# A change to a kernel

A Trainium2 kernel in Tile. Each change is traced through the code before it is run; then its result is given, and at the end why.

## The inputs

From the reference program:

~~~python
D_MODEL = 1024
BATCH = 1
SEQ = 1024
DEPTH = 1
DA_HEADS = 8
DA_HEAD_DIM = 64
DA_V_DIM = 2 * DA_HEAD_DIM
DA_QK_WIDTH = 2 * DA_HEADS * DA_HEAD_DIM
DA_WIDTH = DA_HEADS * DA_V_DIM
GLA_HEADS = 4
GLA_K_DIM = 128
GLA_V_DIM = 256
GLA_QK_WIDTH = GLA_HEADS * GLA_K_DIM
GLA_WIDTH = GLA_HEADS * GLA_V_DIM
GLA_GATE_RANK = 16
GLA_GATE_NORMALIZER = 16.0
GLA_CHUNK = 64
MIX_WIDTH = DA_WIDTH + GLA_WIDTH
Q_BLOCK = 128
NORM_EPS = 1e-6
IN_SPLITS = (DA_QK_WIDTH, DA_QK_WIDTH, DA_WIDTH, DA_WIDTH,
             GLA_QK_WIDTH, GLA_QK_WIDTH, GLA_WIDTH, GLA_WIDTH, GLA_GATE_RANK)
IN_WIDTH = sum(IN_SPLITS)
kernel_name = "hymba_diffattn_gla_sandwich"
_drawn_inputs = setup_inputs
def setup_inputs(seed: int = 0) -> dict:
    key = jax.random.key(seed)
    ks = jax.random.split(key, 14)
    f32 = jnp.float32
    L = DEPTH
    return {
        "x": jax.random.normal(ks[0], (BATCH, SEQ, D_MODEL), f32),
        "pre_norm_g": 1.0 + 0.02 * jax.random.normal(ks[1], (L, D_MODEL), f32),
        "post_norm_g": 1.0 + 0.02 * jax.random.normal(ks[2], (L, D_MODEL), f32),
        "w_in": jax.random.normal(ks[3], (L, D_MODEL, IN_WIDTH), f32) * D_MODEL ** -0.5,
        "w_gk_up": jax.random.normal(ks[4], (L, GLA_GATE_RANK, GLA_QK_WIDTH), f32) * GLA_GATE_RANK ** -0.5,
        "b_gk": 0.01 * jax.random.normal(ks[5], (L, GLA_QK_WIDTH), f32),
        "lambda_q1": 0.1 * jax.random.normal(ks[6], (L, DA_HEAD_DIM), f32),
        "lambda_k1": 0.1 * jax.random.normal(ks[7], (L, DA_HEAD_DIM), f32),
        "lambda_q2": 0.1 * jax.random.normal(ks[8], (L, DA_HEAD_DIM), f32),
        "lambda_k2": 0.1 * jax.random.normal(ks[9], (L, DA_HEAD_DIM), f32),
        "attn_subln_g": 1.0 + 0.02 * jax.random.normal(ks[10], (L, DA_V_DIM), f32),
        "gla_norm_g": 1.0 + 0.02 * jax.random.normal(ks[11], (L, GLA_V_DIM), f32),
        "w_out": jax.random.normal(ks[12], (L, MIX_WIDTH, D_MODEL), f32) * MIX_WIDTH ** -0.5,
    }
def setup_inputs(seed=0):
    import zlib
    import numpy as np
    out = dict(_drawn_inputs(seed))
    spreads = {}
    factors = {'post_norm_g': 3.944,
     'b_gk': 8.0,
     'lambda_q1': 4.685,
     'lambda_k2': 8.0,
     'attn_subln_g': 5.6,
     'gla_norm_g': 5.111}
    for name, (base, spread) in spreads.items():
        noise = np.random.default_rng([zlib.crc32(name.encode()), seed]).standard_normal(out[name].shape)
        drawn = base * np.exp(spread * noise) if base else spread * noise
        out[name] = __import__('jax').numpy.asarray(drawn.astype(out[name].dtype))
    for name, factor in factors.items():
        out[name] = (out[name] * factor).astype(out[name].dtype)
    return out
~~~

## The kernel

This version passes the check below.

~~~python
from contextlib import ExitStack
import concourse.bass as bass
import concourse.tile as tile
from concourse import mybir
from concourse.masks import make_identity
from concourse._compat import with_exitstack
F32 = mybir.dt.float32
F32R = mybir.dt.float32r
AF = mybir.ActivationFunctionType
ALU = mybir.AluOpType
PSUM = bass.MemoryType.PSUM
P = 128
S = 1024
D = 1024
NT = S // P
KT = D // P
HB = 4
DA_HEADS = 8
GLA_HEADS = 4
EPS = 1e-6
BIG = 1e30
LAM_INIT = 0.2
QA, KA, VA, GA, QB, KB, VB, GB, GKL = 0, 1024, 2048, 3072, 4096, 4608, 5120, 6144, 7168
GK_RANK = 16
QSCALE = 128.0 ** -0.5
@with_exitstack
def hymba_kernel(
    ctx: ExitStack,
    tc: tile.TileContext,
    x: bass.AP,
    pre_norm_g: bass.AP,
    post_norm_g: bass.AP,
    w_in: bass.AP,
    w_gk_up: bass.AP,
    b_gk: bass.AP,
    lambda_q1: bass.AP,
    lambda_k1: bass.AP,
    lambda_q2: bass.AP,
    lambda_k2: bass.AP,
    attn_subln_g: bass.AP,
    gla_norm_g: bass.AP,
    w_out: bass.AP,
    out: bass.AP,
):
    nc = tc.nc
    act, dve, pool, pe, sp = nc.scalar, nc.vector, nc.gpsimd, nc.tensor, nc.sync
    def fp(t):
        return t.bitcast(F32)
    def cols(half):
        return slice(half * 512, half * 512 + 512)
    const = ctx.enter_context(tc.tile_pool(name="const", bufs=1))
    pre_g = const.tile([P, KT], F32, name="pre_g")
    ident = const.tile([P, P], F32, name="ident")
    make_identity(nc, ident)
    eps_t = const.tile([P, 1], F32, name="eps_t")
    pool.memset(eps_t, EPS)
    ones = const.tile([P, P], F32R, name="ones")
    pool.memset(fp(ones), 1.0)
    NZ = 512
    maskt = const.tile([P, NZ + P], F32, name="maskt")
    pool.memset(maskt, 0.0)
    pool.affine_select(
        maskt[:, NZ:], maskt[:, NZ:], [[-1, P]], ALU.is_ge, BIG, base=0, channel_multiplier=1
    )
    act.preload_act_table_set("natural_log_exp_and_others")
    dsteps = [const.tile([P, NT], F32, name=f"dstep{g}") for g in range(GLA_HEADS)]
    bgk = const.tile([P, GLA_HEADS], F32, name="bgk")
    sub_g = const.tile([P, 1], F32, name="sub_g")
    gla_g = const.tile([P, 2], F32, name="gla_g")
    lam = const.tile([P, 1], F32, name="lam")
    lams = const.tile([P, 2], F32, name="lams")
    qk_d = {
        n: [tc.dram_tile([2, 2, 64, S], F32, name=f"{n}{h}_d") for h in range(DA_HEADS)]
        for n in "qk"
    }
    v_d = [tc.dram_tile([2, P, NT, P], F32, name=f"v{h}_d") for h in range(DA_HEADS)]
    g_d = [tc.dram_tile([P, S], F32, name=f"g{h}_d") for h in range(DA_HEADS)]
    gq_d = [tc.dram_tile([3, P, S], F32, name=f"gq{g}_d") for g in range(GLA_HEADS)]
    gv_d = [tc.dram_tile([2, P, NT, P], F32, name=f"gv{g}_d") for g in range(GLA_HEADS)]
    gg_d = [tc.dram_tile([2, P, S], F32, name=f"gg{g}_d") for g in range(GLA_HEADS)]
    mixd = tc.dram_tile([2 * D, S], F32, name="mixd")
    yd = [[tc.dram_tile([P, 512], F32, name=f"y{st}{dh}_d") for dh in range(2)] for st in range(NT)]
    psum = ctx.enter_context(tc.tile_pool(name="psum", bufs=1, space=PSUM))
    def bank(i, shape, name):
        return psum.tile(shape, F32, tag=f"b{i}", name=name)
    def mm(*a, **k):
        tc.keep_in_program_order(pe.matmul(*a, **k))
    def tr(dst, src):
        tc.keep_in_program_order(pe.transpose(dst, src, ident))
    hpool_cm = tc.tile_pool(name="hpool", bufs=1, side="right")
    hpool = hpool_cm.__enter__()
    H = {}
    def block(n):
        if n not in H:
            H[n] = [
                hpool.tile([P, HB, 512], F32R, tag=f"{n}_{part}", name=f"{n}_{part}")
                for part in ("hi", "lo")
            ]
        return H[n]
    for n in ("h11", "h12"):
        block(n)
    ap_cm = tc.tile_pool(name="ap", bufs=1)
    ap = ap_cm.__enter__()
    def t2k(tag, bufs, name, dt=F32, shape=(P, 512)):
        return ap.tile(list(shape), dt, tag=tag, name=name, bufs=bufs)
    def t_c(name):
        return t2k("c", 4, name)
    def t_st(name, dt=F32):
        return t2k("st", 4, name, dt)
    pairs = [("VB", g, VB + 256 * g) for g in range(4)]
    pairs += [("QB", 0, QB), ("KB", 0, KB), ("GB", 0, GB), ("GB", 1, GB + 256)]
    pairs += [("QB", 2, QB + 256), ("KB", 2, KB + 256), ("GB", 2, GB + 512), ("GB", 3, GB + 768)]
    for h in range(0, DA_HEADS, 2):
        pairs += [("VA", h, VA + h * P), ("KA", h, KA + h * P), ("QA", h, QA + h * P)]
    pairs += [("GA", h, GA + h * P) for h in range(0, DA_HEADS, 2)]
    raws = {}
    def load_raw(p):
        if p < len(pairs) and p not in raws:
            c0 = pairs[p][2]
            raws[p] = []
            for kh in range(2):
                r = ap.tile([P, HB, 256], F32, tag="raw", name="w_raw", bufs=4)
                rows = slice(kh * 512, kh * 512 + 512)
                sp.dma_start(r, w_in[0, rows, c0 : c0 + 256].rearrange("(k p) c -> p k c", p=P))
                raws[p].append(r)
    order = []
    for p in range(len(pairs)):
        order.append((p, 1))
        if p:
            order.append((p - 1, 3))
        order += [(p, i) for i in (2, 5, 6, 4, 7)]
    order.append((len(pairs) - 1, 3))
    order.remove((1, 1)), order.remove((1, 2))
    order[2:2] = [(1, 1), (1, 2)]
    ts, ws = {}, {}
    def prepare(i):
        if i >= len(order) or i in ws:
            return
        p, n = order[i]
        load_raw(p)
        load_raw(p + 1)
        top, bot = raws[p]
        b11, b12 = top[:, :, :P], top[:, :, P:]
        b21, b22 = bot[:, :, :P], bot[:, :, P:]
        def t(m, eng, a, b):
            ts[p, m] = ap.tile([P, HB, P], F32, tag="T", name=f"t{m}", bufs=3)
            eng.tensor_tensor(ts[p, m], a, b, ALU.subtract)
        if n == 5:
            t(1, dve, b12, b11)
        if n == 6:
            t(2, dve, b22, ts[p, 1])
        if n == 4:
            t(4, pool, b21, ts[p, 2])
        if n == 7:
            t(3, pool, b22, b12)
        src = {1: b11, 2: b21, 3: b22}.get(n)
        if src is None:
            src = ts[p, {5: 1, 6: 2, 4: 4, 7: 3}[n]]
        w = ap.tile([P, 2, HB, P], F32R, tag="ring", name="w", bufs=6)
        act.copy(w[:, 0], src)
        dve.tensor_tensor(w[:, 1], src, fp(w[:, 0]), ALU.subtract)
        ws[i] = w
    LEFT = {1: "h11", 2: "h12", 3: "s4", 4: "h22", 5: "s1", 6: "s2", 7: "s3"}
    def multiply(i, ps, start):
        hi, lo = H[LEFT[order[i][1]]]
        w = ws.pop(i)
        for j, (a, b) in enumerate(((0, hi), (1, hi), (0, lo))):
            for k in range(HB):
                mm(
                    ps, w[:, a, k, :], b[:, k, :],
                    start=(start and j == 0 and k == 0), stop=(j == 2 and k == HB - 1),
                    skip_group_check=not start,
                )
    later = []
    def after(steps, fn):
        later.append([steps, fn])
    def tick():
        for item in list(later):
            item[0] -= 1
            if item[0] <= 0:
                later.remove(item)
                item[1]()
    def turned(c, sink):
        def go():
            pt = bank(6 + go_n[0] % 2, [P, 4, P], "vtr")
            go_n[0] += 1
            for i in range(4):
                tr(pt[:, i, :], c[:, i * P : (i + 1) * P])
            sink(pt)
        after(2, go)
    go_n = [0]
    decs = {}
    def take(kind, n, half, unit, c):
        cs = cols(half)
        if kind in ("QA", "KA"):
            h = n + unit
            st = ap.tile([P, 2, 512], F32R, tag="st", name="qk_st", bufs=2)
            scale = -0.125 if kind == "QA" else 1.0
            act.activation(st[:, 0], c, AF.Copy, scale=scale)
            dve.scalar_tensor_tensor(st[:, 1], c, scale, fp(st[:, 0]), ALU.mult, ALU.subtract)
            d = qk_d["q" if kind == "QA" else "k"][h]
            for m in range(2):
                rows = slice(64 * m, 64 * m + 64)
                sp.dma_start(d[m, :, :, cs].rearrange("t p s -> p t s"), fp(st[rows]))
        elif kind == "VA":
            def sink(pt):
                st = ap.tile([P, 2, 4, P], F32R, tag="st", name="v_st", bufs=2)
                act.copy(st[:, 0], pt)
                dve.tensor_tensor(st[:, 1], pt, fp(st[:, 0]), ALU.subtract)
                for t in range(2):
                    sp.dma_start(v_d[n + unit][t, :, half * 4 : half * 4 + 4, :], fp(st[:, t]))
            turned(c, sink)
        elif kind == "VB":
            def sink(pt):
                st = ap.tile([P, 4, P], F32, tag="st", name="gv_st", bufs=2)
                act.copy(st, pt)
                sp.dma_start(gv_d[n][unit, :, half * 4 : half * 4 + 4, :], st)
            turned(c, sink)
        elif kind in ("GA", "GB"):
            g = ap.tile([P, 512], F32, tag="st", name="g_st", bufs=2)
            act.activation(g, c, AF.Exp, scale=-1.0)
            act.activation(g, g, AF.Ln, bias=1.0)
            act.activation(g, g, AF.Exp, scale=-1.0)
            dve.tensor_tensor(g, c, g, ALU.mult)
            d = g_d[n + unit] if kind == "GA" else gg_d[n][unit]
            sp.dma_start(d[:, cs], g)
        elif kind == "QB":
            g = n + unit
            e_q, _ = decs[g]
            q = ap.tile([P, 2, 512], F32, tag="st", name="gq_st", bufs=2)
            dve.scalar_tensor_tensor(q[:, 0], c, QSCALE, e_q[:, cs], ALU.mult, ALU.mult)
            pool.tensor_tensor(
                q[:, 1].rearrange("p (n i) -> p n i", i=P),
                q[:, 0].rearrange("p (n i) -> p n i", i=P),
                dsteps[g][:, half * 4 : half * 4 + 4].unsqueeze(2).to_broadcast([P, 4, P]),
                ALU.mult,
            )
            sp.dma_start(gq_d[g][0:2, :, cs].rearrange("t p s -> p t s"), q)
        else:
            g = n + unit
            k = ap.tile([P, 512], F32, tag="st", name="gk_st", bufs=2)
            pool.tensor_tensor(k, c, decs[g][1][:, cs], ALU.mult)
            sp.dma_start(gq_d[g][2, :, cs], k)
    sums = {}
    def step(i):
        p, n = order[i]
        kind, m, _ = pairs[p]
        def snap(k, ps):
            b[k] = t2k("s", 2, "s")
            act.copy(b[k], ps)
        if n == 1:
            sums[p] = {"x": bank(p % 2, [P, 512], "x")}
        b = sums[p]
        if n in (2, 4):
            b["y"] = bank(2 + p % 2, [P, 512], "y")
        if n == 5:
            b["z"] = bank(4 + p % 2, [P, 512], "z")
        ps = b[{1: "x", 2: "y", 5: "z", 6: "x", 4: "y", 7: "x", 3: "z"}[n]]
        multiply(i, ps, n not in (6, 7, 3))
        def done(half, unit, p0, p1):
            c = t_c("c")
            dve.tensor_tensor(c, p0, p1, ALU.add)
            take(kind, m, half, unit, c)
        if n == 1:
            snap("s1", ps)
        elif n == 2:
            done(0, 0, ps, b["s1"])
        elif n == 6:
            snap("s2", ps)
        elif n == 7:
            snap("s3", ps)
            done(1, 1, b["z"], b["s3"])
            done(1, 0, b["y"], b["s3"])
        elif n == 3:
            done(0, 1, ps, b["s2"])
        tick()
    dec_n = [0]
    def t_dec(name):
        return ap.tile([P, S], F32, tag="dec", name=name, bufs=4)
    xs, x2 = [], []
    def load_x(st):
        if st < 4:
            if st % 2 == 0:
                tag = ("s4_hi", "s4_lo")[st // 2]
                x2.append(hpool.tile([P, 2, D], F32, tag=tag, name="x2"))
            xt = x2[-1][:, st % 2, :]
        else:
            xt = t_dec("xt")
        sp.dma_start(xt, x[0, st * P : (st + 1) * P, :])
        xs.append(xt)
    def norm_x(st):
        xt = xs[st]
        ssq = const.tile([P, 4], F32, tag="ssq", name="ssq", bufs=4)
        junk = hpool.tile([P, D], F32, tag=("s2_hi", "s2_lo")[st % 2], name="junk")
        act.activation(junk, xt, AF.Square, accum_out=ssq[:, 0:1])
        rstd(nc, ssq, D, eps_t, xt)
    for st in range(4):
        load_x(st)
    sp.dma_start(pre_g, pre_norm_g[0].rearrange("(k p) -> p k", p=P))
    load_raw(0)
    for st in range(4, 8):
        load_x(st)
    gkl = ap.tile([P, S], F32R, tag="gkl", name="gkl")
    keep = ap.tile([P, 512], F32, tag="keep", name="keep")
    up = ap.tile([P, 512], F32R, tag="up", name="up")
    wl = const.tile([P, KT, GK_RANK], F32, name="wl")
    sp.dma_start(wl, w_in[0, :, GKL : GKL + GK_RANK].rearrange("(k p) c -> p k c", p=P))
    load_raw(1)
    for st in range(4):
        norm_x(st)
    def put(ps, k, dst, j):
        hi, lo = dst
        act.activation(hi[:, j], ps, AF.Copy, scale=pre_g[:, k : k + 1])
        dve.scalar_tensor_tensor(
            lo[:, j], ps, pre_g[:, k : k + 1], fp(hi[:, j]), ALU.mult, ALU.subtract
        )
    def turn(ps, half, k):
        for i in range(4):
            tr(ps[:, i * P : (i + 1) * P], xs[half * 4 + i][:, k * P : (k + 1) * P])
    ps = [bank(k, [P, 512], "xT") for k in range(KT)]
    for i in range(4):
        for k in range(KT):
            tr(ps[k][:, i * P : (i + 1) * P], xs[i][:, k * P : (k + 1) * P])
    for k in range(KT):
        put(ps[k], k, H["h11" if k < HB else "h12"], k % HB)
    for st in range(4, 8):
        norm_x(st)
    for i in range(4):
        prepare(i)
    def parts(n, j, f):
        hi, lo = block(n)
        act.copy(hi[:, j], f)
        dve.tensor_tensor(lo[:, j], f, fp(hi[:, j]), ALU.subtract)
    def blocks(j):
        f = {}
        for n in ("h11", "h12"):
            f[n] = t2k("st" if n == "h11" else "T", 2 if n == "h11" else 3, n)
            pool.tensor_tensor(f[n], fp(H[n][0][:, j]), fp(H[n][1][:, j]), ALU.add)
        for n, k in (("h21", j), ("h22", j + HB)):
            ps = bank(6 + (n == "h22"), [P, 512], "xT")
            turn(ps, 1, k)
            f[n] = t2k("c" if n == "h21" else "T", 4 if n == "h21" else 3, n)
            act.activation(f[n], ps, AF.Copy, scale=pre_g[:, k : k + 1])
        parts("h22", j, f["h22"])
        s1 = t2k("c", 4, "s1")
        dve.tensor_tensor(s1, f["h21"], f["h22"], ALU.add)
        parts("s1", j, s1)
        s3 = f["h21"]
        pool.tensor_tensor(s3, f["h11"], f["h21"], ALU.subtract)
        parts("s3", j, s3)
        dve.tensor_tensor(s1, s1, f["h11"], ALU.subtract)
        parts("s2", j, s1)
        pool.tensor_tensor(f["h12"], f["h12"], s1, ALU.subtract)
        return lambda: parts("s4", j, f["h12"])
    ends = []
    for j in range(HB):
        ends.append(blocks(j))
        step(j)
        prepare(j + 4)
    for f in ends:
        f()
    rest = iter(range(4, len(order)))
    made = [4]
    def go(n):
        for _ in range(n):
            i = next(rest, None)
            if i is None:
                return
            made[0] = i + 1
            for a in range(4):
                prepare(i + a)
            step(i)
    def low_rank():
        R = GK_RANK
        pool.memset(keep, 1.0)
        pool.memset(keep.rearrange("p (c i) -> p c i", i=64)[:, :, 0:1], 0.0)
        gk_up = t_c("gk_up")[:R]
        sp.dma_start(gk_up, w_gk_up[0])
        wl2 = ap.tile([P, KT + HB, 64], F32R, tag="dec", name="wl2", bufs=4)
        wd = const.tile([P, HB, R], F32, name="wd")
        pool.memset(fp(wl2), 0.0)
        dve.tensor_tensor(wd, wl[:, HB:], wl[:, :HB], ALU.subtract)
        for dst, src in ((wl2[:, :KT], wl), (wl2[:, KT:], wd)):
            dve.tensor_copy(dst[:, :, :R], src)
            dve.tensor_tensor(dst[:, :, 32 : 32 + R], src, fp(dst[:, :, :R]), ALU.subtract)
        pool.memset(fp(gkl), 0.0)
        pool.memset(fp(up), 0.0)
        dve.tensor_copy(up[0:R], gk_up)
        dve.tensor_copy(up[32 : 32 + R], gk_up)
        dve.tensor_tensor(up[64 : 64 + R], gk_up, fp(up[0:R]), ALU.subtract)
        dve.tensor_tensor(up[96 : 96 + R], gk_up, fp(up[0:R]), ALU.subtract)
        for half in range(2):
            cs = cols(half)
            ps = bank(6 + half, [P, 512], "gkl_ps")
            terms = ((0, "h11"), (HB, "h12")) if half == 0 else ((0, "s1"), (KT, "h22"))
            for part in range(2):
                for o, n in terms:
                    for k in range(HB):
                        mm(
                            ps[:64], wl2[:, o + k, :], H[n][part][:, k, :],
                            start=(part == 0 and o == 0 and k == 0),
                            stop=(part == 1 and o != 0 and k == HB - 1),
                        )
            low = t_c("low")[:R]
            act.copy(low, ps[32 : 32 + R])
            dve.tensor_tensor(low, low, ps[:R], ALU.add)
            dve.tensor_copy(gkl[0:R, cs], low)
            dve.tensor_copy(gkl[64 : 64 + R, cs], low)
            dve.tensor_tensor(gkl[32 : 32 + R, cs], low, fp(gkl[0:R, cs]), ALU.subtract)
            dve.tensor_tensor(gkl[96 : 96 + R, cs], low, fp(gkl[0:R, cs]), ALU.subtract)
            go(1)
    def decay(g):
        b, t = t_dec("b"), t_dec("t")
        for half in range(2):
            cs = cols(half)
            ps = bank(6 + half, [P, 512], "gk")
            mm(ps, up[:, g * P : (g + 1) * P], gkl[:, cs], start=True, stop=True)
            act.activation(t[:, cs], ps, AF.Abs, bias=bgk[:, g : g + 1])
            dve.tensor_scalar(b[:, cs], ps, bgk[:, g : g + 1], 0.0, ALU.add, ALU.min)
        act.activation(t, t, AF.Exp, scale=-1.0)
        act.activation(t, t, AF.Ln, bias=1.0)
        pool.tensor_tensor(t, b, t, ALU.subtract)
        for half in range(2):
            cs = cols(half)
            dve.tensor_tensor_scan(b[:, cs], keep, t[:, cs], 0.0, ALU.mult, ALU.add)
        b4 = b.rearrange("p (n c i) -> p n c i", c=2, i=64)
        dstep = dsteps[g]
        last = const.tile([P, NT, 2], F32, tag="last", name="last", bufs=2)
        dve.tensor_copy(last, b4[:, :, :, 63])
        dve.tensor_tensor(
            b4[:, :, 0, :], b4[:, :, 0, :],
            last[:, :, 0:1].to_broadcast([P, NT, 64]), ALU.subtract,
        )
        dve.tensor_copy(dstep[:, 0:1], last[:, 0, 0:1])
        dve.tensor_tensor(dstep[:, 1:], last[:, 1:, 0], last[:, :-1, 1], ALU.add)
        act.activation(dstep, dstep, AF.Exp, scale=1.0 / 16)
        act.activation(t, b, AF.Exp, scale=-1.0 / 16)
        act.activation(b, b, AF.Exp, scale=1.0 / 16)
        decs[g] = b, t
    go(4)
    sp.dma_start(bgk, b_gk[0].rearrange("(t p) -> p t", p=P))
    low_rank()
    go(3)
    decay(0)
    go(3)
    decay(1)
    sp.dma_start(sub_g, attn_subln_g[0].rearrange("(p o) -> p o", o=1))
    dve.tensor_scalar(sub_g, sub_g, 1.0 - LAM_INIT, None, ALU.mult)
    sp.dma_start(gla_g, gla_norm_g[0].rearrange("(t p) -> p t", p=P))
    lam4 = t_c("lam4").rearrange("p (a b) -> p a b", b=128)[:, :, :64]
    for i, src in enumerate((lambda_q1, lambda_k1, lambda_q2, lambda_k2)):
        sp.dma_start(lam4[:, i, :], src[0:1, :].to_broadcast([P, 64]))
    for i in range(2):
        dve.tensor_tensor(lam4[:, 2 * i, :], lam4[:, 2 * i, :], lam4[:, 2 * i + 1, :], ALU.mult)
        dve.tensor_reduce(lams[:, i : i + 1], lam4[:, 2 * i, :], mybir.AxisListType.X, ALU.add)
    act.activation(lams, lams, AF.Exp)
    dve.tensor_tensor(lam, lams[:, 0:1], lams[:, 1:2], ALU.subtract)
    dve.tensor_scalar(lam, lam, LAM_INIT, None, ALU.add)
    go(order.index((6, 2)) - made[0])
    go(2)
    decay(2)
    go(3)
    decay(3)
    go(len(order))
    for _ in range(4):
        tick()
    ap_cm.__exit__(None, None, None)
    hpool_cm.__exit__(None, None, None)
    def weave(main, fill, m_all, f_all):
        m = f = 0.0
        main, fill = iter(main), iter(fill)
        more = [True, True]
        while more[0] or more[1]:
            if more[0] and (not more[1] or m / m_all <= f / f_all):
                c = next(main, None)
                more[0] = c is not None
                m += c or 0.0
            else:
                c = next(fill, None)
                more[1] = c is not None
                f += c or 0.0
    def chain(*streams):
        for st in streams:
            yield from st
    smp_cm = tc.tile_pool(name="sm", bufs=1, reuse_waits="tile")
    smp = smp_cm.__enter__()
    pp = ctx.enter_context(tc.tile_pool(name="pp", bufs=1, side="right", reuse_waits="tile"))
    last_mix = []
    def mean_square(os, p):
        sq = p.tile([P, 512], F32, tag="r", name="sq", bufs=1)
        sq_hi = p.tile([P, 512], F32R, tag="sq_hi", name="sq_hi", bufs=1)
        sq_lo = p.tile([P, 512], F32R, tag="sq_lo", name="sq_lo", bufs=1)
        pool.tensor_tensor(sq, os[0], os[0], ALU.mult)
        for o in os[1:]:
            sq2 = p.tile([P, 512], F32, tag="sq2", name="sq2", bufs=1)
            act.activation(sq2, o, AF.Square)
            pool.tensor_tensor(sq, sq, sq2, ALU.add)
        act.copy(sq_hi, sq)
        pool.tensor_tensor(sq_lo, sq, fp(sq_hi), ALU.subtract)
        return sq_hi, sq_lo
    def spread(sq, b):
        ms = bank(b, [P, 512], "ms")
        mm(ms, ones, sq[0], start=True, stop=False)
        yield 0.22
        mm(ms, ones, sq[1], start=False, stop=True)
        return ms
    def parts_of(n):
        n = max(n, 256)
        if n <= 512:
            return [(0, n)]
        if n < 768:
            return [(0, n - 256), (n - 256, n)]
        return [(0, 512), (512, n)]
    def load_head(h):
        q, k, ks = (
            [smp.tile([P, S], F32R, tag=f"{n}{m}", name=f"{n}{m}") for m in range(2)]
            for n in ("q", "k", "ks")
        )
        for m in range(2):
            sp.dma_start(fp(q[m]), qk_d["q"][h][m].rearrange("t p s -> (t p) s"))
            sp.dma_start(fp(k[m]), qk_d["k"][h][m].rearrange("t p s -> (t p) s"))
            for t in range(2):
                sp.dma_start(fp(ks[m][64 * t : 64 * t + 64]), qk_d["k"][h][m, 1 - t])
        v = [smp.tile([P, NT, P], F32R, tag=f"v{t}", name=f"v{t}", bufs=2) for t in range(2)]
        for t in range(2):
            sp.dma_start(fp(v[t]), v_d[h][t])
        gate = smp.tile([P, S], F32, tag="gate", name="gate", bufs=1)
        sp.dma_start(gate, g_d[h])
        return q, k, ks, v, gate
    n_sc, n_tr = [0], [0]
    def sc_bank(name, shape):
        n_sc[0] += 1
        return bank(n_sc[0] % 2, shape, name)
    def tr_bank(name, shape):
        n_tr[0] += 1
        return bank(6 + n_tr[0] % 2, shape, name)
    def scores(qb, cur, w):
        q, k, ks = cur[:3]
        n = (qb + 1) * P
        qc = slice(qb * P, (qb + 1) * P)
        st = smp.tile([P, 6], F32, tag="stt", name="stt", bufs=4)
        p0 = pp.tile([P, n + P * (qb % 2 == 0)], F32, tag=f"p0_{qb}", name="p0", bufs=1)
        p1 = smp.tile([P, S], F32, tag="p1", name="p1", bufs=2)
        if qb % 2 == 0:
            pool.memset(p0[:, n:], 0.0)
        for m, p in enumerate((p0, p1)):
            parts = parts_of(n)
            for i, (a, b) in enumerate(parts):
                sc = sc_bank("sc", [P, 512])
                mm(sc[:, : b - a], q[m][:, qc], k[m][:, a:b], start=True, stop=False)
                mm(sc[:, : b - a], q[m][:, qc], ks[m][:, a:b], start=False, stop=True)
                e = min(b, n)
                last = i == len(parts) - 1
                dve.tensor_tensor_reduce(
                    p[:, a:e], sc[:, : e - a],
                    maskt[:, NZ + P - (e - a) :] if last else maskt[:, : e - a],
                    1.0, 3e38 if i == 0 else st[:, 4 + m : 5 + m], ALU.add, ALU.min,
                    st[:, m : m + 1] if last else st[:, 4 + m : 5 + m],
                )
                if last:
                    act.activation(
                        p[:, :n], p[:, :n], AF.Exp, bias=st[:, m : m + 1], scale=-1.0,
                        accum_out=st[:, 2 + m : 3 + m],
                    )
                if last and m:
                    dve.reciprocal(st[:, 4:6], st[:, 2:4])
                    dve.tensor_tensor(st[:, 5:6], st[:, 5:6], lam, ALU.mult)
                    pool.tensor_scalar(
                        p1[:, :n], p1[:, :n], st[:, 5:6], 1.0, ALU.mult, ALU.mult
                    )
                    dve.scalar_tensor_tensor(
                        p0[:, :n], p0[:, :n], st[:, 4:5], p1[:, :n], ALU.mult, ALU.subtract
                    )
                    w[qb] = p0
                yield (b - a) * 2 * 0.000421 * 1.4
    def values(j, w, v, o):
        v_hi, v_lo = v
        po = bank(2, [P, 256], "po")
        def turn(g):
            pt = tr_bank("wtr", [P, 2, 256])
            for t in range(2):
                kt = 2 * g + t
                for i in range(2):
                    tr(pt[:, t, i * P : (i + 1) * P], w[2 * j + i][:, kt * P : (kt + 1) * P])
            hi = smp.tile([P, 2, 256], F32R, tag="wt_hi", name="wt_hi", bufs=3)
            lo = smp.tile([P, 2, 256], F32R, tag="wt_lo", name="wt_lo", bufs=3)
            act.copy(hi, pt)
            dve.tensor_tensor(lo, pt, fp(hi), ALU.subtract)
            return hi, lo
        def times(g, wt):
            hi, lo = wt
            for t in range(2):
                kt = 2 * g + t
                for i, (a, b) in enumerate(((v_hi, hi), (v_lo, hi), (v_hi, lo))):
                    mm(
                        po, a[:, kt, :], b[:, t, :],
                        start=(kt == 0 and i == 0), stop=(kt == 2 * j + 1 and i == 2),
                    )
        ready = []
        for g in range(j + 1):
            ready.append((g, turn(g)))
            yield 0.45 * 0.6
            if len(ready) > 1:
                times(*ready.pop(0))
                yield 0.68 * 0.6
        if j == 0:
            yield None
        times(*ready.pop(0))
        act.copy(o[:, j * 256 : j * 256 + 256], po)
        yield 0.68 * 0.6
    def attn_norm(h, half, o, gate, mix):
        cs = cols(half)
        sq = mean_square([o[:, cs]], smp)
        yield 0.0
        yield 2.0
        n_tr[0] += 1
        ms = yield from spread(sq, 6 + n_tr[0] % 2)
        r = smp.tile([P, 512], F32, tag="r", name="r", bufs=1)
        act.activation(r, ms, AF.Ln, bias=eps_t, scale=1.0 / P)
        act.activation(r, r, AF.Exp, scale=-0.5)
        dve.scalar_tensor_tensor(r, o[:, cs], sub_g, r, ALU.mult, ALU.mult)
        pool.tensor_tensor(mix[:, cs], r, gate[:, cs], ALU.mult)
        if half == 0:
            if h < DA_HEADS - 1:
                sp.dma_start(mixd[h * P : (h + 1) * P, :], mix)
            else:
                last_mix.append(mix)
        yield 0.43
    def mingle(a, b):
        a, b = iter(a), iter(b)
        for c in a:
            yield c
            c = next(b, None)
            if c is not None:
                yield c
        yield from b
    def attention_all():
        carry = iter(())
        tails = {}
        nxt = load_head(0)
        for h in range(DA_HEADS):
            cur = nxt
            v, gate = cur[3], cur[4]
            o = smp.tile([P, S], F32, tag="o", name="o", bufs=1)
            mix = pp.tile([P, S], F32, tag="mix", name="mix", bufs=2)
            w = {}
            yield from scores(7, cur, w)
            yield from mingle(scores(6, cur, w), carry)
            yield from scores(5, cur, w)
            yield from scores(4, cur, w)
            yield from mingle(
                values(3, w, v, o), chain(*(scores(qb, cur, w) for qb in (3, 2, 1, 0)))
            )
            if h + 1 < DA_HEADS:
                nxt = load_head(h + 1)
            yield from values(2, w, v, o)
            yield from mingle(values(1, w, v, o), attn_norm(h, 1, o, gate, mix))
            tail = values(0, w, v, o)
            yield from iter(tail.__next__, None)
            carry = chain(tail, attn_norm(h, 0, o, gate, mix))
        yield from carry
    glp_cm = tc.tile_pool(name="gl", bufs=1, side="right", reuse_waits="tile")
    glp = glp_cm.__enter__()
    def gla(g):
        q, qd, k = (glp.tile([P, S], F32, tag=n, name=n) for n in ("gq", "gqd", "gk"))
        v = [glp.tile([P, NT, P], F32, tag=f"gv{t}", name=f"gv{t}") for t in range(2)]
        gates = [glp.tile([P, S], F32, tag=f"gg{t}", name=f"gg{t}") for t in range(2)]
        sp.dma_start(k, gq_d[g][2])
        sp.dma_start(q, gq_d[g][0])
        for t in range(2):
            sp.dma_start(v[t], gv_d[g][t])
        sp.dma_start(qd, gq_d[g][1])
        for t in range(2):
            sp.dma_start(gates[t], gg_d[g][t])
        o = glp.tile([P, 2, S], F32, tag="go", name="go")
        dstep = dsteps[g]
        made = {}
        def inner(half):
            pa = bank(3, [P, 4, P], "pa")
            for i in range(4):
                c = slice((half * 4 + i) * P, (half * 4 + i + 1) * P)
                mm(pa[:, i, :], k[:, c], q[:, c], start=True, stop=True)
            a = glp.tile([P, 4, P], F32, tag="ga", name="ga", bufs=2)
            act.copy(a, pa)
            pool.affine_select(
                a, a, [[0, 4], [1, P]], ALU.is_ge, 0.0, base=0, channel_multiplier=-1
            )
            yield 0.85
            pk = bank(4, [P, 4, P], "pk")
            for i in range(4):
                c = slice((half * 4 + i) * P, (half * 4 + i + 1) * P)
                tr(pk[:, i, :], k[:, c])
            kn = glp.tile([P, 4, P], F32, tag="gkn", name="gkn", bufs=2)
            act.copy(kn, pk)
            made[half] = a, kn
            yield 0.45
        yield from inner(0)
        u = None
        for n in range(NT):
            half, i = divmod(n, 4)
            if n == 2:
                yield from inner(1)
            a, kn = made[half]
            c = slice(n * P, n * P + P)
            if n % 2 == 0:
                po = bank(5, [P, 2, 2, P], "gpo")
            u1 = u
            if n < NT - 1:
                kv = bank(3 if n % 2 else 4, [P, 256], "kv")
                for t in range(2):
                    mm(
                        kv[:, t * P : (t + 1) * P], kn[:, i, :], v[t][:, n, :],
                        start=True, stop=True,
                    )
                u = glp.tile([P, 256], F32, tag="gu", name="gu", bufs=3)
                if u1 is None:
                    dve.tensor_copy(u, kv)
                else:
                    dve.scalar_tensor_tensor(
                        u, u1, dstep[:, n : n + 1], kv, ALU.mult, ALU.add
                    )
                yield 0.43
            for t in range(2):
                oc = po[:, n % 2, t, :]
                mm(oc, v[t][:, n, :], a[:, i, :], start=True, stop=(u1 is None))
                if u1 is not None:
                    mm(oc, u1[:, t * P : (t + 1) * P], qd[:, c], start=False, stop=True)
            if n % 2:
                to = o[:, :, (n - 1) * P : (n + 1) * P].rearrange("p t (c i) -> p c t i", i=P)
                act.copy(to, po)
            yield 0.86
        mix = [glp.tile([P, S], F32, tag=f"gmix{t}", name="gmix") for t in range(2)]
        for half in range(2):
            cs = cols(half)
            sq = mean_square([o[:, t, cs] for t in range(2)], glp)
            yield 2.0
            ms = yield from spread(sq, 5)
            r = glp.tile([P, 512], F32, tag="r", name="r", bufs=1)
            act.activation(r, ms, AF.Ln, bias=eps_t, scale=1.0 / 256)
            act.activation(r, r, AF.Exp, scale=-0.5)
            for t in range(2):
                dve.scalar_tensor_tensor(
                    o[:, t, cs], o[:, t, cs], gla_g[:, t : t + 1], r, ALU.mult, ALU.mult
                )
                pool.tensor_tensor(mix[t][:, cs], o[:, t, cs], gates[t][:, cs], ALU.mult)
            yield 0.43
        for t in range(2):
            e = D + g * 256 + t * P
            sp.dma_start(mixd[e : e + P, :], mix[t])
    md = mixd.rearrange("(e p) s -> p e s", p=P)
    wop = []
    def out_weights(es):
        got = {}
        for e in es:
            raw = wop[0].tile([P, D], F32, tag="m_raw", name="wo_raw", bufs=2)
            sp.dma_start(raw, w_out[0, e * P : (e + 1) * P, :])
            hi = wop[0].tile([P, D], F32R, tag=f"wo_hi{e % 8}", name="wo_hi", bufs=1)
            lo = wop[0].tile([P, D], F32R, tag=f"wo_lo{e % 8}", name="wo_lo", bufs=1)
            act.copy(hi, raw)
            dve.tensor_tensor(lo, raw, fp(hi), ALU.subtract)
            got[e] = hi, lo
        return got
    def mix_part(st, eh):
        rows = slice(st * P, (st + 1) * P)
        raw = wop[0].tile([P, 8, P], F32, tag="m_raw", name="m_raw", bufs=2)
        n = 8 if eh else 7
        sp.dma_start(raw[:, :n, :], md[:, eh * 8 : eh * 8 + n, rows])
        hi = wop[0].tile([P, 8, P], F32R, tag="m_hi", name="m_hi", bufs=2)
        lo = wop[0].tile([P, 8, P], F32R, tag="m_lo", name="m_lo", bufs=2)
        act.copy(hi[:, :n, :], raw[:, :n, :])
        dve.tensor_tensor(lo[:, :n, :], raw[:, :n, :], fp(hi[:, :n, :]), ALU.subtract)
        if n == 7:
            act.copy(hi[:, 7, :], last_mix[0][:, rows])
            dve.tensor_tensor(lo[:, 7, :], last_mix[0][:, rows], fp(hi[:, 7, :]), ALU.subtract)
        return hi, lo
    def times(ps, part, wo, eh, dh):
        mh, ml = part
        for e in range(8):
            hi, lo = wo[eh * 8 + e]
            for i, (a, b) in enumerate(((mh, hi), (ml, hi), (mh, lo))):
                mm(
                    ps, a[:, e, :], b[:, cols(dh)],
                    start=(e == 0 and i == 0), stop=(e == 7 and i == 2),
                )
            yield 0.69
    def gla_and_out():
        for g in range(GLA_HEADS):
            yield from gla(g)
        glp_cm.__exit__(None, None, None)
        wop.append(
            ctx.enter_context(
                tc.tile_pool(name="wop", bufs=1, side="right", reuse_waits="tile")
            )
        )
        wo = out_weights(range(8, 16))
        part = mix_part(0, 1)
        for st in range(NT):
            nxt = mix_part(st + 1, 1) if st + 1 < NT else None
            for dh in range(2):
                ps = bank(3 + (2 * st + dh) % 3, [P, 512], "ypart")
                yield from times(ps, part, wo, 1, dh)
                y = smp.tile([P, 512], F32, tag="yst", name="yst", bufs=1)
                act.copy(y, ps)
                sp.dma_start(yd[st][dh], y)
            part = nxt
    weave(attention_all(), gla_and_out(), 8 * 23.3, 4 * 19.0 + 16 * 5.6)
    smp_cm.__exit__(None, None, None)
    wo = out_weights(range(8))
    fin = ctx.enter_context(tc.tile_pool(name="fin", bufs=2, reuse_waits="tile"))
    post_g = fin.tile([P, D], F32, name="post_g", bufs=1)
    sp.dma_start(post_g, post_norm_g[0:1, :].to_broadcast([P, D]))
    part = mix_part(0, 0)
    for st in range(NT):
        rows = slice(st * P, (st + 1) * P)
        nxt = mix_part(st + 1, 0) if st + 1 < NT else None
        xt = fin.tile([P, D], F32, name="xt")
        yp = fin.tile([P, D], F32, name="yp")
        y = fin.tile([P, D], F32, name="y")
        ssq = fin.tile([P, 4], F32, name="ssq")
        sp.dma_start(xt, x[0, rows, :])
        for dh in range(2):
            sp.dma_start(yp[:, cols(dh)], yd[st][dh])
        for dh in range(2):
            cs = cols(dh)
            ps = bank((2 * st + dh) % 8, [P, 512], "yps")
            for _ in times(ps, part, wo, 0, dh):
                pass
            dve.tensor_tensor(yp[:, cs], ps, yp[:, cs], ALU.add)
            junk = fin.tile([P, 512], F32, name="junk")
            act.activation(junk, yp[:, cs], AF.Square, accum_out=ssq[:, 2 + dh : 3 + dh])
            dve.tensor_tensor(y[:, cs], yp[:, cs], post_g[:, cs], ALU.mult)
        part = nxt
        dve.tensor_tensor(ssq[:, 0:1], ssq[:, 2:3], ssq[:, 3:4], ALU.add)
        rstd(nc, ssq, D, eps_t)
        for dh in range(2):
            cs = cols(dh)
            dve.scalar_tensor_tensor(y[:, cs], y[:, cs], ssq[:, 1:2], xt[:, cs], ALU.mult, ALU.add)
            sp.dma_start(out[0, rows, cs], y[:, cs])
def rstd(nc, t, n, eps_t, x=None):
    nc.vector.tensor_scalar(t[:, 0:1], t[:, 0:1], 1.0 / n, EPS, ALU.mult, ALU.add)
    nc.scalar.activation(t[:, 1:2], t[:, 0:1], AF.Ln)
    nc.scalar.activation(t[:, 1:2], t[:, 1:2], AF.Exp, scale=-0.5)
    nc.vector.scalar_tensor_tensor(
        t[:, 2:3], t[:, 1:2], t[:, 1:2], t[:, 0:1], ALU.mult, ALU.mult
    )
    nc.vector.tensor_scalar(t[:, 2:3], t[:, 2:3], -0.5, 1.5, ALU.mult, ALU.add)
    if x is None:
        nc.vector.tensor_tensor(t[:, 1:2], t[:, 1:2], t[:, 2:3], ALU.mult)
    else:
        nc.vector.tensor_scalar(x, x, t[:, 1:2], t[:, 2:3], ALU.mult, ALU.mult)
_INS = [
    "x", "pre_norm_g", "post_norm_g", "w_in", "w_gk_up", "b_gk", "lambda_q1", "lambda_k1",
    "lambda_q2", "lambda_k2", "attn_subln_g", "gla_norm_g", "w_out",
]
_TC = {"schedule_with_timeline_sim": True}
_OUTS = [((1, 1024, 1024), "float32")]
def kernel(**inputs):
    import numpy as _np
    import concourse.bacc as _bacc
    import concourse.tile as _tile
    from concourse import mybir as _mybir
    from concourse.bass_utils import run_bass_kernel_spmd as _run
    nc = _bacc.Bacc("TRN2", target_bir_lowering=False, num_devices=1)
    arrays, args = {}, []
    for name in _INS:
        a = _np.ascontiguousarray(inputs[name])
        arrays[f"in_{name}_dram"] = a
        args.append(nc.dram_tensor(f"in_{name}_dram", a.shape, _mybir.dt.from_np(a.dtype), kind="ExternalInput").ap())
    for i, (shape, dtype) in enumerate(_OUTS):
        dt = _mybir.dt.from_np(_np.dtype(dtype))
        args.append(nc.dram_tensor(f"out_{i}_dram", shape, dt, kind="ExternalOutput").ap())
    with _tile.TileContext(nc, **_TC) as tc:
        hymba_kernel(tc, *args)
    r = _run(nc, [arrays], core_ids=[0])
    got = tuple(r.results[0][f"out_{i}_dram"] for i in range(len(_OUTS)))
    return got[0]
~~~

## The check

Each version is built for the chip and then run in the instruction-level simulator with its race detector on. The run must end, and the outputs must be finite and agree with the reference within bounds. A version can fail by a data race, a semaphore race, a deadlock, NaN or inf, wrong values, a read of memory that it has not written, or a refusal by the build. The simulator fills memory that was never written with NaN and refuses most reads of bytes that still belong to an earlier tile. Tile gives a tile its slot at its first write; tiles of one tag take their slots in the order in which the code first writes them, while other ready work may be reordered; a deadlock over slots is found when the kernel is built.

## Change 1, to the kernel above

~~~diff
--- before.py
+++ after.py
@@ -99,6 +99,7 @@
         return H[n]
     for n in ("h11", "h12"):
         block(n)
+    kp = ctx.enter_context(tc.tile_pool(name="kp", bufs=1))
     ap_cm = tc.tile_pool(name="ap", bufs=1)
     ap = ap_cm.__enter__()
     def t2k(tag, bufs, name, dt=F32, shape=(P, 512)):
@@ -276,7 +277,8 @@
         tick()
     dec_n = [0]
     def t_dec(name):
-        return ap.tile([P, S], F32, tag="dec", name=name, bufs=4)
+        dec_n[0] += 1
+        return kp.tile([P, S], F32, tag=("k0", "k1", "q0", "q1")[dec_n[0] % 4], name=name)
     xs, x2 = [], []
     def load_x(st):
         if st < 4:
@@ -300,9 +302,9 @@
     load_raw(0)
     for st in range(4, 8):
         load_x(st)
-    gkl = ap.tile([P, S], F32R, tag="gkl", name="gkl")
-    keep = ap.tile([P, 512], F32, tag="keep", name="keep")
-    up = ap.tile([P, 512], F32R, tag="up", name="up")
+    gkl = kp.tile([P, S], F32R, tag="ks0", name="gkl")
+    ku = kp.tile([P, 2, 512], F32R, tag="ks1", name="ku")
+    up, keep = ku[:, 0], fp(ku)[:, 1]
     wl = const.tile([P, KT, GK_RANK], F32, name="wl")
     sp.dma_start(wl, w_in[0, :, GKL : GKL + GK_RANK].rearrange("(k p) c -> p k c", p=P))
     load_raw(1)
@@ -354,9 +356,11 @@
         return lambda: parts("s4", j, f["h12"])
     ends = []
     for j in range(HB):
-        ends.append(blocks(j))
         step(j)
         prepare(j + 4)
+        if j:
+            ends.append(blocks(j - 1))
+    ends.append(blocks(HB - 1))
     for f in ends:
         f()
     rest = iter(range(4, len(order)))
@@ -376,7 +380,7 @@
         pool.memset(keep.rearrange("p (c i) -> p c i", i=64)[:, :, 0:1], 0.0)
         gk_up = t_c("gk_up")[:R]
         sp.dma_start(gk_up, w_gk_up[0])
-        wl2 = ap.tile([P, KT + HB, 64], F32R, tag="dec", name="wl2", bufs=4)
+        wl2 = kp.tile([P, KT + HB, 64], F32R, tag="q0", name="wl2")
         wd = const.tile([P, HB, R], F32, name="wd")
         pool.memset(fp(wl2), 0.0)
         dve.tensor_tensor(wd, wl[:, HB:], wl[:, :HB], ALU.subtract)
@@ -513,7 +517,7 @@
         return [(0, 512), (512, n)]
     def load_head(h):
         q, k, ks = (
-            [smp.tile([P, S], F32R, tag=f"{n}{m}", name=f"{n}{m}") for m in range(2)]
+            [kp.tile([P, S], F32R, tag=f"{n}{m}", name=f"{n}{m}") for m in range(2)]
             for n in ("q", "k", "ks")
         )
         for m in range(2):
@@ -659,12 +663,14 @@
             yield from iter(tail.__next__, None)
             carry = chain(tail, attn_norm(h, 0, o, gate, mix))
         yield from carry
+    w1p = ctx.enter_context(tc.tile_pool(name="w1p", bufs=1, side="right", reuse_waits="tile"))
     glp_cm = tc.tile_pool(name="gl", bufs=1, side="right", reuse_waits="tile")
     glp = glp_cm.__enter__()
+    norms = []
     def gla(g):
         q, qd, k = (glp.tile([P, S], F32, tag=n, name=n) for n in ("gq", "gqd", "gk"))
         v = [glp.tile([P, NT, P], F32, tag=f"gv{t}", name=f"gv{t}") for t in range(2)]
-        gates = [glp.tile([P, S], F32, tag=f"gg{t}", name=f"gg{t}") for t in range(2)]
+        gates = [glp.tile([P, S], F32, tag=f"gg{t}", name=f"gg{t}", bufs=2) for t in range(2)]
         sp.dma_start(k, gq_d[g][2])
         sp.dma_start(q, gq_d[g][0])
         for t in range(2):
@@ -672,7 +678,7 @@
         sp.dma_start(qd, gq_d[g][1])
         for t in range(2):
             sp.dma_start(gates[t], gg_d[g][t])
-        o = glp.tile([P, 2, S], F32, tag="go", name="go")
+        o = glp.tile([P, 2, S], F32, tag="go", name="go", bufs=2)
         dstep = dsteps[g]
         made = {}
         def inner(half):
@@ -729,11 +735,13 @@
                 to = o[:, :, (n - 1) * P : (n + 1) * P].rearrange("p t (c i) -> p c t i", i=P)
                 act.copy(to, po)
             yield 0.86
-        mix = [glp.tile([P, S], F32, tag=f"gmix{t}", name="gmix") for t in range(2)]
+        norms.append(gla_norm(g, o, gates))
+    def gla_norm(g, o, gates):
         for half in range(2):
             cs = cols(half)
             sq = mean_square([o[:, t, cs] for t in range(2)], glp)
-            yield 2.0
+            for _ in range(5):
+                yield 0.0
             ms = yield from spread(sq, 5)
             r = glp.tile([P, 512], F32, tag="r", name="r", bufs=1)
             act.activation(r, ms, AF.Ln, bias=eps_t, scale=1.0 / 256)
@@ -742,27 +750,28 @@
                 dve.scalar_tensor_tensor(
                     o[:, t, cs], o[:, t, cs], gla_g[:, t : t + 1], r, ALU.mult, ALU.mult
                 )
-                pool.tensor_tensor(mix[t][:, cs], o[:, t, cs], gates[t][:, cs], ALU.mult)
+                pool.tensor_tensor(gates[t][:, cs], o[:, t, cs], gates[t][:, cs], ALU.mult)
             yield 0.43
         for t in range(2):
             e = D + g * 256 + t * P
-            sp.dma_start(mixd[e : e + P, :], mix[t])
+            sp.dma_start(mixd[e : e + P, :], gates[t])
     md = mixd.rearrange("(e p) s -> p e s", p=P)
     wop = []
-    def out_weights(es):
-        got = {}
-        for e in es:
-            raw = wop[0].tile([P, D], F32, tag="m_raw", name="wo_raw", bufs=2)
-            sp.dma_start(raw, w_out[0, e * P : (e + 1) * P, :])
-            hi = wop[0].tile([P, D], F32R, tag=f"wo_hi{e % 8}", name="wo_hi", bufs=1)
-            lo = wop[0].tile([P, D], F32R, tag=f"wo_lo{e % 8}", name="wo_lo", bufs=1)
-            act.copy(hi, raw)
-            dve.tensor_tensor(lo, raw, fp(hi), ALU.subtract)
-            got[e] = hi, lo
-        return got
+    NW1 = 2
+    wo = {}
+    def out_weights(e):
+        wp = w1p if e % 8 < NW1 else wop[0]
+        raw = w1p.tile([P, D], F32, tag="m_raw", name="wo_raw", bufs=2)
+        sp.dma_start(raw, w_out[0, e * P : (e + 1) * P, :])
+        hi, lo = (
+            wp.tile([P, D], F32R, tag=f"wo_{n}{e % 8}", name=f"wo_{n}") for n in ("hi", "lo")
+        )
+        act.copy(hi, raw)
+        dve.tensor_tensor(lo, raw, fp(hi), ALU.subtract)
+        wo[e] = hi, lo
     def mix_part(st, eh):
         rows = slice(st * P, (st + 1) * P)
-        raw = wop[0].tile([P, 8, P], F32, tag="m_raw", name="m_raw", bufs=2)
+        raw = w1p.tile([P, 8, P], F32, tag="m_raw", name="m_raw", bufs=2)
         n = 8 if eh else 7
         sp.dma_start(raw[:, :n, :], md[:, eh * 8 : eh * 8 + n, rows])
         hi = wop[0].tile([P, 8, P], F32R, tag="m_hi", name="m_hi", bufs=2)
@@ -773,7 +782,7 @@
             act.copy(hi[:, 7, :], last_mix[0][:, rows])
             dve.tensor_tensor(lo[:, 7, :], last_mix[0][:, rows], fp(hi[:, 7, :]), ALU.subtract)
         return hi, lo
-    def times(ps, part, wo, eh, dh):
+    def times(ps, part, eh, dh):
         mh, ml = part
         for e in range(8):
             hi, lo = wo[eh * 8 + e]
@@ -784,28 +793,38 @@
                 )
             yield 0.69
     def gla_and_out():
+        yield 8.0
+        last = iter(())
         for g in range(GLA_HEADS):
-            yield from gla(g)
+            yield from mingle(gla(g), last)
+            last = norms.pop()
+            if g == 3:
+                for e in range(NW1):
+                    out_weights(8 + e)
+        yield from (2.0 * (c == 0.0) + c for c in last)
         glp_cm.__exit__(None, None, None)
         wop.append(
             ctx.enter_context(
                 tc.tile_pool(name="wop", bufs=1, side="right", reuse_waits="tile")
             )
         )
-        wo = out_weights(range(8, 16))
+        for e in range(8 + NW1, 16):
+            out_weights(e)
         part = mix_part(0, 1)
+        yield 6.0
         for st in range(NT):
             nxt = mix_part(st + 1, 1) if st + 1 < NT else None
             for dh in range(2):
                 ps = bank(3 + (2 * st + dh) % 3, [P, 512], "ypart")
-                yield from times(ps, part, wo, 1, dh)
+                yield from times(ps, part, 1, dh)
                 y = smp.tile([P, 512], F32, tag="yst", name="yst", bufs=1)
                 act.copy(y, ps)
                 sp.dma_start(yd[st][dh], y)
             part = nxt
-    weave(attention_all(), gla_and_out(), 8 * 23.3, 4 * 19.0 + 16 * 5.6)
+    weave(attention_all(), gla_and_out(), 8 * 23.3, 4 * 14.2 + 8 + 16 * 5.6 + 20)
     smp_cm.__exit__(None, None, None)
-    wo = out_weights(range(8))
+    for e in range(8):
+        out_weights(e)
     fin = ctx.enter_context(tc.tile_pool(name="fin", bufs=2, reuse_waits="tile"))
     post_g = fin.tile([P, D], F32, name="post_g", bufs=1)
     sp.dma_start(post_g, post_norm_g[0:1, :].to_broadcast([P, D]))
@@ -823,7 +842,7 @@
         for dh in range(2):
             cs = cols(dh)
             ps = bank((2 * st + dh) % 8, [P, 512], "yps")
-            for _ in times(ps, part, wo, 0, dh):
+            for _ in times(ps, part, 0, dh):
                 pass
             dve.tensor_tensor(yp[:, cs], ps, yp[:, cs], ALU.add)
             junk = fin.tile([P, 512], F32, name="junk")
~~~

### Trace

1. Diff, hunk by hunk.
 - A pool `kp` (left, bufs=1) is opened before `ap`.
 - `t_dec` rotates over `kp` tags k1, q0, q1, k0.
 - `gkl` moves to ks0. `up` and `keep` become the halves of one tile `ku` in ks1.
 - `blocks(j-1)` now follows `step(j)`.
 - `wl2` takes tag q0.
 - `load_head` takes q, k, ks from `kp`.
 - A pool `w1p` (right) is added. `gates` and `go` get bufs=2, and `gmix` is removed.
 - The GLA normalisation becomes a generator `gla_norm`, mingled into the next head's `gla`. Five `yield 0.0` precede `spread(sq, 5)`, which is PSUM bank 5.
 - `out_weights` takes one e and fills the dict `wo`; `times` loses its `wo` argument. The weave totals change.

2. `t_dec` slots. The counter rises before use, so xt 4..7 take k1, q0, q1, k0. Next `wl2` takes q0. `decay(0)` takes b=k1, t=q0; `decay(1)` takes q1, k0; `decay(2)` takes k1, q0; `decay(3)` takes q1, k0. Does `decay(2)` wait for readers that come later? Its k1 and q0 hold `decs[0]`, read by pairs 4 and 5 (QB 0, KB 0). The last such `take` is at (5,3), which `order` places right after (6,1). `decay(2)` runs after (6,2) and (6,5), so every reader precedes it. `wl2` is read only inside `low_rank`, before `decay(0)`. These close.

3. `ku`. `up = ku[:, 0]` is [P,512] F32R and `keep = fp(ku)[:, 1]` is [P,512] F32. `pool.memset(keep, 1.0)` and `pool.memset(fp(up), 0.0)` write both before use. Their columns are disjoint. `load_head(0)` takes ks0 and ks1 after the last `decay`. Nothing is read unwritten.

4. The moved `blocks`. `order[0..3]` is (0,1), (0,2), (1,1), (1,2), and `LEFT` maps these to h11 and h12, written by `put`. The s and h22 blocks are first needed by `step(4)`, after `ends`. Tag T (3 slots) is now written in the order t1, t2, h12_0, h22_0, t4, h12_1, h22_1, t3, h12_2, h22_2, h12_3, h22_3. Can h22_1 be starved? t4 is held only until its w copies, and their ring slot comes free with step 0. h12_0 is freed by `ends[0]`, which depends only on s4's slot (x2, already transposed) and may be scheduled early. Tag c is c0, h21_0, s1_0, h21_1, s1_1, c1, and so on. c1 stays until the `go` after step 4, leaving three slots for pairs that free themselves. No cycle appears.

5. Space while `glp` is open, in bytes per partition:
 - const: 4960 (maskt 2560, ident 512, ones 512, wl 512, wd 256, the rest small and padded to 32).
 - kp: 6·4096 = 24576.
 - smp: stt 128, p1 8192, v 16384, gate 4096, wt 12288, o 4096, r/sq_hi/sq_lo 6144, yst 2048 = 53376.
 - pp: p0 20480 + mix 8192 = 28672.
 - w1p: m_raw 8192 + four weights 16384 = 24576.
 - glp: gq/gqd/gk 12288, gv 8192, gg 16384, go 16384, ga and gkn 8192, gu 3072, r/sq_hi/sq_lo/sq2 8192 = 72704.
 The total is 208864. The Trainium skill's SBUF page gives 224 KiB less 16 KiB of DMA scratch, that is 212992. It fits with about 4,000 to spare. `wop` later needs 65536, below `glp`'s 72704.

6. Bank 5. `gla` uses `po = bank(5, ...)` for each pair of n; `gla_norm` uses `spread(sq, 5)`. Both carry tag b5 of a bufs=1 pool, so only one is live at a time. Before the change the norm ran after all eight n. Now `mingle(gla(g), last)` interleaves them, and `mm` wraps every matmul in `tc.keep_in_program_order`. Does an `ms` lifetime ever cross a `po` lifetime in program order?

 Yields of `gla(g)`: inner(0) gives 1, 2. n=0 gives 3 (kv), then its `oc` matmuls, 4. n=1 gives 5, then `oc` and `act.copy(to, po)`, 6. n=2 gives 7, 8 from inner(1), 9 (kv), `oc`, 10. n=3 gives 11, 12. n=4 gives 13 (kv), `oc`, 14. n=5 gives 15, 16. n=6 gives 17, 18. n=7 has no kv and gives 19. So `po` is written or awaited in program order between yields 3 and 6, 9 and 12, 13 and 16, 17 and 19.

 `mingle` makes the k-th `next(b)` right after yield k. For `gla_norm`: calls 1 to 5 return the five 0.0. Call 6 issues the first `ms` matmul and returns 0.22. Call 7 issues the second, runs the Ln that reads `ms`, and returns 0.43. Call 8 starts half 1, and calls 8 to 12 return its five 0.0. Call 13 issues the first `ms` matmul of half 1. Call 14 issues the second.

7. Half 0: calls 6 and 7 sit after yields 6 and 7. `po` of n=0,1 was copied before yield 6, and `po` of n=2 is first written after yield 9. This half is safe.

8. Half 1: call 13 follows yield 13 (kv of n=4) and issues `mm(ms, ones, sq[0], start=True, stop=False)`, so `ms` takes b5. `gla` then resumes after yield 13 and issues `mm(oc, v[t][:, n, :], a[:, i, :], ...)` for n=4, the first write of a new `po`, also b5. Only then does call 14 issue `mm(ms, ones, sq[1], start=False, stop=True)` and the Ln that would free `ms`. Program order on TensorE is therefore ms matmul 1, po matmuls, ms matmul 2. The po matmul needs the slot that `ms` frees after matmul 2, and matmul 2 may not pass the po matmul.

9. Could reordering rescue it? Pulling matmul 2 forward would, but both go through `mm` and so are kept in program order. Giving `po` the slot first does not help, since ms matmul 1 precedes po's matmuls and po ends only at n=5. `weave` only decides when attention code runs between yields; it cannot swap items inside this stream. The pattern is first met in `gla(1)`, with `last = norms.pop()` from head 0.

10. Remaining places. `wo[e]` is filled before `times` reads it: 8 and 9 at g == 3, 10..15 before the loop, 0..7 before the last phase. `gates` is written in place by a Pool multiply of SBUF operands, which is legal. The `gla_norm` DMA to `mixd` is issued before `mix_part`. Nothing fails earlier.

11. Forecast: the circular wait on tag b5 in head 1's mingled norm holds on every schedule that keeps matmul order, so the build should find a deadlock. The residual doubt is how strictly `keep_in_program_order` binds, since its body is not printed.

Verdict before the run: it deadlocks (chance of passing: 14 in 100).

### Result

The version deadlocked.

~~~text
DeadlockException: Deadlock detected!
Tile wo_raw_7281 (needed by I-7282, InstDMACopy from kernel.py::765) is waiting for a slot of tag 'm_raw' of pool 'w1p' (bufs=2); all of that tag's slots are held by wo_raw_7269, wo_raw_7275.
Tile gg0_6024 (needed by I-6031, InstDMACopy from kernel.py::680) is waiting for a slot of tag 'gg0' (without tag= or offset=, a tile's tag is its name) of pool 'gl' (bufs=2); all of that tag's slots are held by gg0_5262, gg0_5635.
Tile gg1_6025 (needed by I-6032, InstDMACopy from kernel.py::680) is waiting for a slot of tag 'gg1' (without tag= or offset=, a tile's tag is its name) of pool 'gl' (bufs=2); all of that tag's slots are held by gg1_5263, gg1_5636.
Tile p0_6296 (needed by I-6298, InstMemset from kernel.py::549) is waiting for a slot of tag 'p0_6' of pool 'pp' (bufs=1); all of that tag's slots are held by p0_5663.
Tile q0_6051 (needed by I-6057, InstDMACopy from kernel.py::524) is waiting for a slot of tag 'q0' (without tag= or offset=, a tile's tag is its name) of pool 'kp' (bufs=1); all of that tag's slots are held by q0_5434.
Tile k0_6053 (needed by I-6058, InstDMACopy from kernel.py::525) is waiting for a slot of tag 'k0' (without tag= or offset=, a tile's tag is its name) of pool 'kp' (bufs=1); all of that tag's slots are held by k0_5436.
Tile ks0_6055 (needed by I-6059, InstDMACopy from kernel.py::527) is waiting for a slot of tag 'ks0' (without tag= or offset=, a tile's tag is its name) of pool 'kp' (bufs=1); all of that tag's slots are held by ks0_5438.
Tile q1_6052 (needed by I-6061, InstDMACopy from kernel.py::524) is waiting for a slot of tag 'q1' (without tag= or offset=, a tile's tag is its name) of pool 'kp' (bufs=1); all of that tag's slots are held by q1_5435.
Tile k1_6054 (needed by I-6062, InstDMACopy from kernel.py::525) is waiting for a slot of tag 'k1' (without tag= or offset=, a tile's tag is its name) of pool 'kp' (bufs=1); all of that tag's slots are held by k1_5437.
[cut]
~~~

## Trying a fix

Step 8 found it. `gg0_6024` and `gg1_6025` wait while head 0's `gg0_5262` and `gg1_5262`'s successor `gg1_5263` stay held: that head's norm stopped at call 13's `ms`. Shortening half 1 by one `yield 0.0` puts calls 12 and 13 between two `po` tiles.

~~~diff
--- before.py
+++ after.py
@@ -741,5 +741,5 @@
             cs = cols(half)
             sq = mean_square([o[:, t, cs] for t in range(2)], glp)
-            for _ in range(5):
+            for _ in range(5 - half):
                 yield 0.0
             ms = yield from spread(sq, 5)
~~~

Half 0 keeps calls 6 and 7. Half 1 now yields zero on calls 8 to 11 and multiplies on calls 12 and 13: the earlier `po` is copied before yield 12, and the next is first written after yield 13. Both `ms` lifetimes then close on b5. No tile is added, so space is unchanged. The count rests on the yields of `gla`. The remaining risk is a second fault hidden in the later output phase. Chance of passing: 86 in 100.

The patched version passed the check.

The printed part of the message names no tile of tag `b5`, so the try reads that wait from the code; the pass of the patch, which changes that one count alone, bears it out. The run confirms the placing of calls 12 and 13; it was not run on a chip. The patch cures the fault and keeps the mingling, giving up one `yield 0.0` of half 1's spacing. "`gg1_5262`'s successor" is wrong: 5262 belongs to `gg0_5262`, and `gg1_5263` is its own tile. `spread` still pauses between its matmuls, so another yield in `gla` could bring the overlap back; issuing both in one call at the same place would also serve.

## Why change 1 failed

A tile in a one-slot PSUM tag has to close before another tile of that tag is first written, when the matmul that closes it is kept behind the matmul that opens the other. This comes from `mm` and `bank` in the code and from the rule of the slot at first write. Before the change the norm of a head began after all eight n, when no `po` was open.

On a chip. The build stops while the instructions are being ordered, so no program exists and nothing reaches a chip.

The trace in hindsight. The forecast was right, and steps 6 to 9 decided it; their calls 13 and 14 around the n=4 `oc` matmuls hold.

Step 2 is false in one place: "The last such `take` is at (5,3)". There n=3 runs `done(0, 1, ...)`, so unit 1 gives g=1 and reads `decs[1]`. The last reader of `decs[0]` is (5,7), still before `decay(2)`.

Step 5's 208864 bytes recounts correctly. Step 9 leaned on the unprinted `keep_in_program_order`; the deadlock bears that reading out. The patched version keeps the `T` and `c` order of step 4 and the space of step 5, and it passed, so those doubts are settled for the check.

To carry over. When a generator is interleaved with another that shares a one-slot PSUM tag, count both yield by yield, and check that, where matmuls are kept in program order, no open tile still has a matmul to come when the other stream first writes that tag.
